# A change to a kernel

A Trainium2 kernel in raw Bass. Each change is traced through the code before it is run; then its result is given, and at the end why.

## The inputs

From the reference program:

~~~python
D_MODEL = 1024
BATCH = 1
SEQ = 256
DEPTH = 2
DEC_BATCH = 8
DEC_SEQ = 4
PAST_LEN = 256
PAGE_SIZE = 128
POOL_WIDTH = D_MODEL // 4
POOL_WINDOWS = (2, 4, 8, 16)
POOL_GROUPS = len(POOL_WINDOWS)
POOL_GROUP_WIDTH = POOL_WIDTH // POOL_GROUPS
POOL_BUF = max(POOL_WINDOWS) - 1
CONV_WIDTH = D_MODEL // 4
CONV_K = 31
CONV_BUF = CONV_K - 1
ATT_HEADS = 4
ATT_HEAD_DIM = D_MODEL // 8
ATT_WIDTH = ATT_HEADS * ATT_HEAD_DIM
ROT_DIM = ATT_HEAD_DIM // 4
ROPE_THETA = 500000.0
MOBA_BLOCK = 256
MOBA_TOPK = 3
MOBA_QUERY_ROWS = 128
MIX_WIDTH = POOL_WIDTH + CONV_WIDTH + ATT_WIDTH
IN_WIDTH = POOL_WIDTH + 2 * CONV_WIDTH + 3 * ATT_WIDTH
N_MEM = 256
MEM_HEADS = 4
MEM_HEAD_DIM = D_MODEL // MEM_HEADS
D_FF = ((8 * D_MODEL // 3 + 127) // 128) * 128
EPS = 1e-6
kernel_name = 'hybrid_pool_conv_moba_decoder_step'
~~~

The reference program's inputs, by name, type and shape:

~~~text
x_prompt: float32 [1, 256, 1024]
x_sample: float32 [8, 4, 1024]
cache_att_k: float32 [2, 20, 128, 4, 128]
cache_att_v: float32 [2, 20, 128, 4, 128]
cache_mem_k: float32 [2, 8, 256, 4, 256]
cache_mem_v: float32 [2, 8, 256, 4, 256]
state_pool: float32 [2, 8, 15, 256]
state_conv: float32 [2, 8, 30, 256]
page_table: int32 [8, 2]
mem_prompt: float32 [1, 256, 1024]
ln_ffn1: float32 [2, 1024]
w_ffn1_in: float32 [2, 1024, 5632]
w_ffn1_out: float32 [2, 2816, 1024]
ln_mix: float32 [2, 1024]
w_in: float32 [2, 1024, 2304]
pool_w: float32 [2, 4, 64, 64]
pool_scale: float32 [2, 256]
conv_dw_w: float32 [2, 31, 256]
conv_dw_b: float32 [2, 256]
conv_ln_g: float32 [2, 256]
conv_ln_b: float32 [2, 256]
conv_pw_w: float32 [2, 256, 256]
conv_pw_b: float32 [2, 256]
att_q_norm: float32 [2, 128]
att_k_norm: float32 [2, 128]
w_out: float32 [2, 1024, 1024]
ln_cross: float32 [2, 1024]
ln_mem: float32 [2, 1024]
w_cq: float32 [2, 1024, 1024]
w_ckv: float32 [2, 1024, 2048]
cq_norm: float32 [2, 256]
ck_norm: float32 [2, 256]
w_co: float32 [2, 1024, 1024]
ln_ffn2: float32 [2, 1024]
w_ffn2_in: float32 [2, 1024, 5632]
w_ffn2_out: float32 [2, 2816, 1024]
~~~

## The kernel

This version passes the check below. Parts that the changes do not touch are left out, as marked.

~~~python
from contextlib import ExitStack
import numpy as np
import concourse.bass as bass
from concourse import mybir
F32 = mybir.dt.float32
F32R = mybir.dt.float32r
I32 = mybir.dt.int32
ACT = mybir.ActivationFunctionType
ALU = mybir.AluOpType
AX = mybir.AxisListType
P = 128
D_MODEL, SEQ, DEPTH, SAMPLES, NEW, PAST, PAGE = 1024, 256, 2, 8, 4, 256, 128
TS = SAMPLES * NEW
T = SEQ + TS
KD = D_MODEL // P
D_FF = ((8 * D_MODEL // 3 + 127) // 128) * 128
KF = D_FF // P
POOL_W, CONV_W, HEADS, DH = 256, 256, 4, 128
ATT_W = HEADS * DH
WINDOWS = (2, 4, 8, 16)
PBUF, CONV_K = max(WINDOWS) - 1, 31
CBUF = CONV_K - 1
N_MEM, MDH = 256, 256
PAGES = PAST // PAGE
ROPE_DIM, THETA = DH // 4, 500000.0
EPS = 1e-6
MASKED = -1e30
PX = PBUF + SEQ + SAMPLES * (PBUF + NEW)
CX = CBUF + SEQ + SAMPLES * (CBUF + NEW)
ROWS = SAMPLES * HEADS * NEW
COLS = {}
# ... lines 32 to 35 left out
N_CONST = _at
PROWS = {}
# ... lines 38 to 43 left out
N_PROWS = _at
PARAMS_BY_POOL = ("conv_dw_w", "conv_dw_b", "conv_ln_g", "conv_ln_b", "conv_pw_b")
PARAMS_BY_ACT = tuple(_n for _n in PROWS if _n not in PARAMS_BY_POOL)
CX_ORDER = []
# ... lines 48 to 50 left out
MIX_ORDER = (["state_in"] + ["win"] * 6 + ["qk_stat", "win"] + ["qk_root"] * 4 + ["win"] + ["rope"] * 2 + ["att_k"] + ["rope"] * 2 + ["att_s", "att_k", "att_s"]
             + ["att_k"] * 2 + ["win"] + ["att_k"] * 2 + ["att_pt"] * 2 + ["att_k"] * 2 + ["tok"] * 3 + ["pool", "state_out"]
             + ["att_o"] * 2 + ["pw", "att_so"])
WIN_COLUMNS = (1, 2, 3, 4, 5, 6, 0, 7, 8)
UNITS, TURNS = {}, {}
# ... lines 56 to 65 left out
N_UNITS = _u
RING_UNITS = N_UNITS + N_UNITS % 2
N_TURNS = _t
assert N_TURNS % 2 == 0
ROPE_ORDER = (0, 2, 1, 3)
FIRST = 0
UNIT = 2048
OUT_PARTS = (8, 8, KF - 16)
def shape_constants():
    c = np.zeros((P, N_CONST), np.float32)
    def put(name, a):
        c[:a.shape[0], COLS[name][0]:COLS[name][0] + a.shape[1]] = a
# ... lines 78 to 86 left out
    inv, first = np.zeros((P, 2), np.float32), np.zeros((P, 2, max(WINDOWS)), np.float32)
    for g, win in enumerate(WINDOWS):
        rows = slice(64 * (g % 2), 64 * (g % 2) + 64)
# ... lines 90 to 101 left out
def trunk_kernel(nc, a, o):
    with ExitStack() as ctx:
        cursor = [nc.sbuf_base + (-nc.sbuf_base) % 64]
        def at(name, shape, dt, offset):
            return nc.alloc_sbuf_tensor_at(name, [P, *shape], dt, offset=offset)
        def region(n_elems):
            start = cursor[0]
            cursor[0] += 4 * n_elems
            cursor[0] += (-cursor[0]) % 32
            return start
        def sb(name, shape, dt=F32):
            return at(name, shape, dt, region(int(np.prod(shape))))
# ... lines 114 to 166 left out
        win_a = at("win_a", [PX], F32, kt_at + 8192)
        win_b = at("win_b", [PX], F32, kt_at + 8192 + 1696)
        win_c = at("win_c", [PX], F32, kt_at + 8192 + 2 * 1696)
# ... lines 170 to 177 left out
        def az(name, shape):
            start = zpos[0]
            zpos[0] += (4 * int(np.prod(shape)) + 31) // 32 * 32
            assert zpos[0] <= arena + 8 * KF * T, name
            return at(name, shape, F32, start)
# ... lines 183 to 187 left out
        pxt = az("pool_ext", [2, PX])
# ... lines 189 to 201 left out
        G = ctx.enter_context(nc.psum_tensor("pairs", [P, 2, 2, 512], F32))
        M = ctx.enter_context(nc.psum_tensor("fixed", [P, 4, 512], F32))
        SCORES, STAT, OUTS, NEWS = 0, 1, 2, 3
        def sem(name):
            return ctx.enter_context(nc.semaphore(name))
# ... lines 207 to 222 left out
        pooled, fresh_ready = sem("pooled"), sem("fresh_ready")
        kv_landed = [sem(f"kv_landed{i}") for i in range(4)]
        conv_new_done = sem("conv_new_done")
# ... lines 226 to 229 left out
        r_ready, pool_in, y_rounded = sem("r_ready"), sem("pool_in"), sem("y_rounded")
# ... lines 231 to 242 left out
        sp_passed, pool_passed, pe_passed = sem("sp_passed"), sem("pool_passed"), sem("pe_passed")
        x_sample_rows = mem_kt[0:TS, 1, 0:4, :].rearrange("p k c -> p (k c)")
        def cc(name, parts=P):
            return const[0:parts, COLS[name][0]:COLS[name][1]]
        ident = cc("ident")
        def par(L, name, k=0):
            r = PROWS[name][0] + k
            return prm_all[:, L, r:r + 1]
        def ap(t, offset, dims, parts=P, part0=0):
            full = t[part0:part0 + parts]
            return bass.AP(tensor=full.tensor, offset=full.offset + offset, ap=[[full.ap[0][0], parts], *dims])
        def into_row(h):
            at_h = COLS["pick"][0] + KD - 1 - h
            return const[:, at_h:at_h + KD]
        def from_row(h):
            return ap(const, COLS["ident"][0] + h, [[0, P]], KD)
        def conv_new(c):
            return cxt[:, c, CBUF + SEQ:].rearrange("p (b r) -> p b r", b=SAMPLES)
        sm = lambda i, n=1: small[:, i:i + n]
        eps = sm(0)
        def pool_diff(c):
            return pool_d[:, c, :]
        def diagonal(c):
            return ap(diag, c * SAMPLES * HEADS * TS, [[HEADS * TS + NEW, SAMPLES], [TS, HEADS], [1, NEW]])
        def spread_q(dve, att):
            for d in range(1 if att else 2):
                src = ap(z, (0 if att else d * T) + SEQ, [[NEW, SAMPLES], [T if att else 2 * T, HEADS], [1, NEW]])
                last = dve.tensor_copy(diagonal(d), src)
            last.then_inc(q_diag_ready, 1)
        def spread_p(dve):
            for c in range(2):
                ins = dve.tensor_copy(diagonal(c), M[:, SCORES, c * P:(c + 1) * P].rearrange("p (h b t) -> p b h t", h=HEADS, b=SAMPLES))
            return ins
        def head_rows(h):
            return slice(TS * h, TS * h + TS)
        def normalise_probs(dve, L, exp_sem, exp_value, tile, parts, done):
            dve.wait_ge(exp_sem, exp_value)
            dve.reciprocal(sm(48, 8), sm(24, 8))
            dve.drain()
            for h in range(HEADS):
                for c, s in enumerate(parts):
                    dve.tensor_scalar(tile[:, h, s], tile[:, h, s], sm(48 + 2 * h + c), None, ALU.mult).then_inc(done, 1)
        def raw_value(L, i, u):
            per_layer = RING_UNITS // 2 - (u % 2) * (RING_UNITS - N_UNITS)
            return 32 * (L * per_layer + i + u // 2 + 1)
        def half_value(L, i, u, half):
            return L * (2 * RING_UNITS) + i * 4 + (2 * u + half + 1)
        def half_inc(u, half):
            return 1 + (2 * (RING_UNITS - N_UNITS) if (u == N_UNITS - 1 and half) else 0)
        def turn_value(L, i, t):
            return L * N_TURNS + i * 2 + (t + 1)
        def passed(L, i, t):
            return turn_value(L, i, t) + 2
# ... lines 296 to 308 left out
        def chunks_of(u):
            for f in ("f1out", "f2out"):
                if UNITS[f] <= u < UNITS[f] + 12:
                    return OUT_PARTS[(u - UNITS[f]) % 3]
            return 8
        def kv_slot(n):
            return n % 2 + (2 if n >= SAMPLES and n % 4 >= 2 else 0)
        def by_act(mem, n):
            return not mem and (2 <= n < SAMPLES + 2 or n in (SAMPLES + 4, SAMPLES + 5))
        def kv_sem(mem, n):
            return act_landed[n % 2] if by_act(mem, n) else kv_landed[kv_slot(n)]
        def kv_value(L, mem, n):
            sizes = [(m, i, PAGES - (PAGES - 1) * m) for m in (False, True) for i in range(2 * SAMPLES) if kv_sem(m, i) is kv_sem(mem, n)]
            done = sum(size for m, i, size in sizes if (m, i) <= (mem, n))
            return L * (16 * sum(size for *_, size in sizes)) + 16 * done
        def page_numbers(eng, n):
            return [eng.value_load(pages[0:1, i:i + 1], min_val=0, max_val=a["cache_att_k"].shape[1] - 1)
                    for i in range((n % SAMPLES) * PAGES, (n % SAMPLES + 1) * PAGES)]
        def load_pages(eng, L, n, numbers):
            cache = a["cache_att_k"] if n < SAMPLES else a["cache_att_v"]
            tile = (att_v2 if kv_slot(n) >= 2 else att_kv)[:, n % 2]
            for c, which in enumerate(numbers):
                eng.dma_start(tile[:, c, :], cache[L, bass.ds(which, 1), :, :, :].rearrange("o p h d -> p (o h d)")
                              ).then_inc(kv_sem(False, n), 16)
        def load_params(eng, names, landed):
            for name in names:
                r, n = PROWS[name]
                src = a[name]
                if name == "conv_dw_w":
                    src = src.rearrange("l j (c p) -> (j c) l p", p=P)
                else:
                    src = src.rearrange("l (c p) -> c l p", p=P)
                eng.dma_start(param_rows[r:r + n, :, :], src).then_inc(landed, 16)
        block = ctx.enter_context(nc.Block())
        @block.sync
        def _(sp):
# ... lines 345 to 347 left out
            def load(L, i, u, src, nk=8, gates=False):
                sp.wait_ge(lo_ready, half_value(L, i, u, 1))
                sp.sem_inc(sp_passed, 1)
                dst = raw[:, u % 2, 0:nk * 256]
                if gates:
                    dst = dst.rearrange("p (k g c) -> p k g c", g=2, c=P)
                    for g in range(2):
                        sp.dma_start(dst[:, :, g, :], src[:, :, g, :]).then_inc(raw_landed[u % 2], 16)
                else:
                    sp.dma_start(dst.rearrange("p (k c) -> p k c", c=256), src).then_inc(raw_landed[u % 2], 32)
            def ffn_in(L, name, w):
                v = w.rearrange("l (k p) (g m c) -> l m p k g c", p=P, g=2, c=P)
                for j in range(2):
                    load(L, FIRST, UNITS[name] + j, v[L, j], gates=True)
                if L == 0 and name == "f1in":
                    sp.dma_start(const[:, P:], a["shape_constants"][:, P:]).then_inc(const_landed, 16)
                    sp.dma_start(rows_in[:, 1, :, :], a["mem_prompt"].rearrange("o (c p) d -> p (o c) d", p=P)).then_inc(mem_landed, 16)
                    sp.dma_start(pages[:, :], a["page_table"].rearrange("(o b) c -> o (b c)", o=1)).then_inc(pages_landed, 16)
                with sp.Fori(1, KF // 2) as i:
                    for j in range(2):
                        load(L, i, UNITS[name] + j, v[L, i * 2 + j], gates=True)
            def ffn_out(L, name, w):
                v = w.rearrange("l (k p) (m c) -> l m p k c", p=P, c=256)
                for m in range(4):
                    for n, nk in enumerate(OUT_PARTS):
                        load(L, 0, UNITS[name] + 3 * m + n, v[L, m, :, 8 * n:8 * n + nk, :], nk)
            def square(L, name, w, order):
                v = w.rearrange("l (k p) (m c) -> l m p k c", p=P, c=256)
                for n, m in enumerate(order):
                    load(L, 0, UNITS[name] + n, v[L, m])
# ... lines 378 to 387 left out
            for m in range(4):
                s = slice(2 * m * P, 2 * (m + 1) * P)
                sp.wait_ge(rows_ready, m + 1)
                sp.dma_start(o["y_prompt"].rearrange("o (c p) d -> p (o c) d", p=P)[:, :, s], y_rows[:, 0:2, s]).then_inc(final_landed, 16)
                sp.wait_ge(sample_rows_ready, m + 1)
                sp.dma_start(o["y_sample"].rearrange("b t d -> (b t) d")[:, s], y_rows[0:TS, 2, s]).then_inc(final_landed, 16)
            sp.wait_ge(final_landed, 128)
        @block.gpsimd
        def _(pool):
            pool.memset(ones[:, :], 1.0).then_inc(fills_done, 1)
            pool.memset(eps, EPS).then_inc(fills_done, 1)
            pool.memset(diag[:, :, :, :], 0.0).then_inc(fills_done, 1)
            pool.memset(pool_w[:, :, :], 0.0).then_inc(fills_done, 1)
            load_params(pool, PARAMS_BY_POOL, rows_landed)
            pool.dma_start(o["s_pool"][:, :, 0:PBUF - NEW, :], a["state_pool"][:, :, NEW:PBUF, :]).then_inc(carry_landed, 16)
            pool.dma_start(o["s_conv"][:, :, 0:CBUF - NEW, :], a["state_conv"][:, :, NEW:CBUF, :]).then_inc(carry_landed, 16)
            pool.wait_ge(pages_landed, 16)
            pool.wait_ge(fills_done, 4)
            pool.wait_ge(start_taken, 6)
            pool.wait_ge(const_landed, 16)
            def pooling(c):
                def add(out, a, b):
                    return pool.tensor_tensor(out, a, b, ALU.add)
                e = pxt[:, c, :]
                low, high = slice(0, 64), slice(64, P)
                inv = cc("inv_win")[:, c:c + 1]
                first = cc("inv_first").rearrange("p (c t) -> p c t", c=2)[:, c, :]
                w, w0 = slice(PBUF, PX), slice(PBUF, PBUF + max(WINDOWS))
                add(win_a[:, 1:], e[:, 1:], e[:, :-1])
                pool.drain()
                if c == 0:
                    sums = win_a, win_b
                    add(win_b[high, 3:], win_a[high, 3:], win_a[high, 1:-2])
                else:
                    sums = win_c, win_a
                    add(win_b[:, 3:], win_a[:, 3:], win_a[:, 1:-2])
                    pool.drain()
                    add(win_c[:, 7:], win_b[:, 7:], win_b[:, 3:-4])
                    pool.drain()
                    add(win_a[high, 15:], win_c[high, 15:], win_c[high, 7:-8])
                pool.drain()
                for g, s in zip(sums, (low, high)):
                    pool.tensor_scalar(pool_diff(c)[s, w], g[s, w], inv[s, :], None, ALU.mult)
                pool.drain()
                for g, s in zip(sums, (low, high)):
                    pool.tensor_tensor(pool_diff(c)[s, w0], g[s, w0], first[s, :], ALU.mult)
                pool.drain()
                ins = pool.tensor_tensor(pool_diff(c)[:, w], pool_diff(c)[:, w], e[:, w], ALU.subtract)
                pool.drain()
                return ins
            for L in range(DEPTH):
                pool.wait_ge(mixer_idle, L + 1)
                for g in range(4):
                    s = slice(64 * (g % 2), 64 * (g % 2) + 64)
                    pool.dma_start(pool_w[s, g // 2, s], a["pool_w"][L, g]).then_inc(mixer_params, 16)
                pool.dma_start(pw_w[:, :, :], a["conv_pw_w"][L].rearrange("(k p) c -> p k c", p=P)).then_inc(mixer_params, 16)
                pool.dma_start(ck_gain[:, :], a["ck_norm"][L].partition_broadcast(P)).then_inc(mixer_params, 16)
                pool.dma_start(pool_rows[0:120, :], a["state_pool"][L].rearrange("b r c -> (b r) c")).then_inc(states_in, 16)
                pool.dma_start(conv_rows[0:120, :, :], a["state_conv"][L].rearrange("(n b) r c -> (b r) n c", n=2)).then_inc(states_in, 16)
                for n in range(2):
                    load_pages(pool, L, n, page_numbers(pool, n))
                pool.wait_ge(pool_in, L + 1)
                pool.sem_inc(pool_passed, 1)
                for c in range(2):
                    pooling(c)
                pool.sem_inc(pooled, 1)
                for c in range(2):
                    windows = ap(cxt, c * CX + CBUF + SEQ, [[CBUF + NEW, SAMPLES], [1, NEW], [1, CONV_K]])
                    taps = ap(prm_all, L * N_PROWS + PROWS["conv_dw_w"][0] + c, [[0, SAMPLES], [0, NEW], [2, CONV_K]])
                    products = ap(tap_products, 0, [[NEW * CONV_K, SAMPLES], [CONV_K, NEW], [1, CONV_K]])
                    pool.tensor_tensor(products, windows, taps, ALU.mult)
                    pool.drain()
                    left = CONV_K
                    while left > 1:
                        half = (left + 1) // 2
                        first = ap(tap_products, 0, [[CONV_K, TS], [1, left - half]])
                        pool.tensor_tensor(first, first, ap(tap_products, half, [[CONV_K, TS], [1, left - half]]), ALU.add)
                        pool.drain()
                        left = half
                    pool.tensor_scalar(conv_acc[:, c, SEQ:T], ap(tap_products, 0, [[CONV_K, TS]]), par(L, "conv_dw_b", c), None, ALU.add)
                    pool.drain()
                pool.sem_inc(conv_new_done, 1)
                for b in (2, 3, 6, 7):
                    numbers = page_numbers(pool, b)
                    if b < 4:
                        pool.wait_ge(score_done, L * (2 * SAMPLES) + SAMPLES)
                    else:
                        pool.wait_ge(v_used, L * (2 * SAMPLES) + b - 4 + 1)
                    pool.sem_inc(pool_passed, 1)
                    load_pages(pool, L, SAMPLES + b, numbers)
                pool.wait_ge(acc_free, passed(L, 0, TURNS["state_out"][0]))
                for name, tile in (("att_k", k_tok), ("att_v", v_tok)):
                    pool.dma_start(o["p_" + name][L].rearrange("o (c p) h d -> p (o c) (h d)", p=P), tile[:, 0:2, :]).then_inc(out_landed, 16)
                    pool.dma_start(o["s_" + name][L].rearrange("b t h d -> (b t) (h d)"), tile[0:TS, 2, :]).then_inc(out_landed, 16)
                pool.dma_start(o["s_pool"][L][:, PBUF - NEW:PBUF, :], sstate[0:TS, 0:POOL_W]).then_inc(out_landed, 16)
                pool.dma_start(o["s_conv"][L][:, CBUF - NEW:CBUF, :], sstate[0:TS, POOL_W:]).then_inc(out_landed, 16)
                pool.dma_start(o["p_pool"][L, 0], pstate[0:PBUF, 0, :]).then_inc(out_landed, 16)
                pool.dma_start(o["p_conv"][L, 0], pstate[0:CBUF, 1, :]).then_inc(out_landed, 16)
                pool.wait_ge(out_landed, L * 160 + 128)
                pool.sem_inc(tiles_free, 1)
                pool.wait_ge(conv_silu, L + 1)
                for n in range(2 * SAMPLES):
# ... lines 490 to 496 left out
                    else:
                        pool.wait_ge(v_used, L * (2 * SAMPLES) + SAMPLES + b - 4 + 1)
                    pool.sem_inc(pool_passed, 1)
                    cache = a["cache_mem_k"] if b < 0 else a["cache_mem_v"]
                    tile = (mem_v2 if kv_slot(n) >= 2 else mem_kv)[:, n % 2]
# ... lines 502 to 506 left out
                pool.wait_ge(out_landed, L * 160 + 160)
                pool.sem_inc(tiles_free, 1)
            pool.wait_ge(carry_landed, 32)
        @block.scalar
        def _(act):
            def copy(out, in_):
                return act.activation(out, in_, ACT.Copy)
            def split(L, i, u, base=0):
                n = chunks_of(u) * 128
                act.wait_ge(raw_landed[u % 2], raw_value(L, i, u))
                kind, n_before = release(u)
                if kind == "turn":
                    act.wait_ge(acc_ready, passed(L, i, n_before))
                else:
                    act.wait_ge(unit_used, L * 16 + n_before + 1)
                for half in range(2):
                    s = slice(half * n, half * n + n)
                    copy(w_hi[:, u % 2, s], raw[:, u % 2, s]).then_inc(hi_ready, half_inc(u, half))
            NORMS = ("ln_ffn1", "ln_mix", "ln_cross", "ln_ffn2")
            def norm_in(L, n, m):
                if n == 0 and L == 0:
                    act.wait_ge(start_taken, 6)
                elif n == 0:
                    act.wait_ge(acc_free, passed(L - 1, 0, TURNS["f2out"][m]))
                else:
                    act.wait_ge(acc_free, passed(L, 0, TURNS[("", "f1out", "wout", "co")[n]][m]))
                for k in (2 * m, 2 * m + 1):
                    act.activation(h_hi[:, k, :], x[:, k, :], ACT.Copy, scale=par(L, NORMS[n], k)).then_inc(x_rounded, 1)
                act.activation(x_squares[:, 2 * m:2 * m + 2, :], x[:, 2 * m:2 * m + 2, :], ACT.Square).then_inc(sq_ready, 1)
            def norm_root(L, n):
                act.wait_ge(stat_ready, L * 4 + n + 1)
                act.activation(norm_r[:, :], M[:, STAT, 0:T], ACT.Sqrt, bias=eps, scale=1.0 / D_MODEL).then_inc(root_ready, 1)
            def ffn(L, first, fin, fout):
                u0 = UNITS[fin]
                def pair_in(i):
                    for j in range(2):
                        split(L, i, u0 + j + 1)
                        if i is FIRST and j == 0:
                            norm_root(L, 3 * first)
                        act.wait_ge(gate_scaled, L * (2 * KF) + i * 2 + (first * KF + j + 1))
                        act.activation(gate_up[:, 0, :], gate_up[:, 0, :], ACT.Silu).then_inc(silu_ready, 1)
                pair_in(FIRST)
# ... lines 549 to 564 left out
            def memory_squares():
                act.wait_ge(mem_landed, 16)
                for c in range(2):
                    act.activation(mem_squares[:, c, :], rows_in[:, 1, c, :], ACT.Square, accum_out=sm(1 + c))
                act.drain()
                act.activation(sm(3, 2), sm(1, 2), ACT.Sqrt, bias=eps, scale=1.0 / D_MODEL).then_inc(mem_sq, 1)
# ... lines 571 to 578 left out
                def key_half(L, t, n, out):
                    act.wait_ge(acc_ready, passed(L, 0, t))
                    copy(out, G[:, t % 2, 0, :]).then_inc(kt_half, 1)
# ... lines 582 to 595 left out
                def prompt_exp(h):
                    act.wait_ge(p_bias, L * 2 + 1)
                    for c, s in ((0, slice(0, 128)), (1, slice(128, 384))):
                        act.activation(probs[:, h, s], probs[:, h, s], ACT.Exp, bias=sm(16 + 2 * h + c), scale=DH ** -0.5,
                                       accum_out=sm(24 + 2 * h + c)).then_inc(p_exp, 1)
# ... lines 601 to 713 left out
        def _(dve):
            def tt(out, in0, in1, op):
                return dve.tensor_tensor(out, in0, in1, op)
            def stt(out, in0, scalar, in1, op0, op1):
                return dve.scalar_tensor_tensor(out, in0, scalar, in1, op0, op1)
            def split(L, i, u):
                n = chunks_of(u) * 128
                for half in range(2):
                    s = slice(half * n, half * n + n)
                    dve.wait_ge(hi_ready, half_value(L, i, u, half))
                    tt(w_lo[:, u % 2, s], raw[:, u % 2, s], w_hi[:, u % 2, s].bitcast(F32), ALU.subtract
                       ).then_inc(lo_ready, half_inc(u, half))
            def hi_lo(items, done, first_step=None):
                n = len(items)
                for k in range(n + 2):
# ... lines 729 to 738 left out
            NORMS = ("ln_ffn1", "ln_mix", "ln_cross", "ln_ffn2")
            def norm_in(L, n, m):
                for k in (2 * m, 2 * m + 1):
                    dve.wait_ge(x_rounded, L * 32 + 8 * n + k + 1)
                    stt(h_lo[:, k, :], x[:, k, :], par(L, NORMS[n], k), h_hi[:, k, :].bitcast(F32), ALU.mult, ALU.subtract).then_inc(h_ready, 1)
                if m > 0:
                    dve.wait_ge(sq_ready, L * 16 + 4 * n + m + 1)
                    ins = tt(x_squares[:, 0:2, :], x_squares[:, 0:2, :], x_squares[:, 2 * m:2 * m + 2, :], ALU.add)
                    if m == 3:
                        ins.then_inc(sq_summed, 1)
                    else:
                        dve.drain()
            def norm_root(L, n):
                dve.wait_ge(root_ready, L * 4 + n + 1)
                dve.reciprocal(norm_r[:, :], norm_r[:, :])
                dve.drain()
            def scaled(out, in_):
                return tt(out, in_, ap(norm_r, 0, [[0, 2], [1, T]]), ALU.mult)
            def free(ins):
                return ins.then_inc(acc_free, 1)
            def acc(L, t, i=0):
                dve.wait_ge(acc_ready, passed(L, i, t))
                return G[:, t % 2, :, :]
            def residual(L, t, m, scale):
                pair = acc(L, t)
                free(stt(x[:, 2 * m:2 * m + 2, :], pair[:, :, 0:T], scale, x[:, 2 * m:2 * m + 2, :], ALU.mult, ALU.add))
            def ffn(L, which, fin, fout):
                u0, t0 = UNITS[fin], TURNS[fin][0]
                def pair_in(i):
                    for j in range(2):
# ... lines 769 to 781 left out
                        dve.drain()
                        tt(lo, gate_up[:, 1, :], hi.bitcast(F32), ALU.subtract).then_inc(g_ready, 1)
                pair_in(FIRST)
                with dve.Fori(1, KF // 2) as i:
# ... lines 786 to 807 left out
            def memory_scaled():
                dve.wait_ge(mem_sq, 1)
                dve.reciprocal(sm(3, 2), sm(3, 2))
                dve.drain()
                for c in range(2):
                    dve.tensor_scalar(rows_in[:, 1, c, :], rows_in[:, 1, c, :], sm(3 + c), None, ALU.mult).then_inc(mem_norm, 1)
            def memory_taken():
                for n in range(4):
                    dve.wait_ge(mem_turned, n + 1)
                    dve.tensor_copy(mem_t[:, 2 * n:2 * n + 2, :], M[:, n, :].rearrange("p (k t) -> p k t", k=2)).then_inc(mem_taken, 1)
            def final_rows(m):
                dve.wait_ge(final_turned, m + 1)
                dve.tensor_copy(y_rows[:, 0:2, 2 * m * P:2 * (m + 1) * P], M[:, 2 * (m % 2), :].rearrange("p (c d) -> p c d", c=2)
                                ).then_inc(rows_ready, 1)
            dve.sem_inc(acc_free, 2)
            dve.sem_inc(lo_ready, 4)
            dve.sem_inc(mixer_idle, 1)
            for n in range(6):
                dve.wait_ge(start_turned, n + 1)
# ... lines 827 to 835 left out
            for L in range(DEPTH):
# ... lines 837 to 841 left out
                dve.wait_ge(const_landed, 16)
                dve.memset(pxt[:, :, 0:PBUF], 0.0)
                dve.memset(cxt[:, :, 0:CBUF], 0.0)
                def pool_new(c):
                    return pxt[:, c, PBUF + SEQ:].rearrange("p (b r) -> p b r", b=SAMPLES)
                pair = acc(L, TURNS["state_in"][0])
                for c in range(2):
                    for half in range(2):
                        dve.tensor_copy(conv_new(c)[:, 4 * half:4 * half + 4, 0:CBUF],
                                        pair[:, 0, 240 * c + 120 * half:240 * c + 120 * half + 120].rearrange("p (b r) -> p b r", b=4))
                    last = dve.tensor_copy(pool_new(c)[:, :, 0:PBUF], pair[:, 1, 120 * c:120 * c + 120].rearrange("p (b r) -> p b r", b=SAMPLES))
                free(last)
                def taps(j0, j1):
                    for j in range(j0, j1):
                        w = PROWS["conv_dw_w"][0] + 2 * j
                        for c in range(2):
                            out, src = conv_acc[:, c, 0:SEQ], cxt[:, c, j:j + SEQ]
                            if j == 0:
                                dve.tensor_scalar(out, src, prm_all[:, L, w + c:w + c + 1], par(L, "conv_dw_b", c), ALU.mult, ALU.add)
                            else:
                                stt(out, src, prm_all[:, L, w + c:w + c + 1], out, ALU.mult, ALU.add)
                        dve.drain()
                def win(n, j0=0, j1=0):
                    split(L, 0, UNITS["win"] + n + 1)
                    if n == 0:
                        norm_root(L, 1)
                    dve.drain()
                    taps(j0, j1)
                    if n == 8:
                        dve.wait_ge(acc_free, passed(L, 0, TURNS["win"][n] - 1))
                    return acc(L, TURNS["win"][n])
                free(scaled(conv_a[:, :, :], win(0)[:, :, 0:T]))
                free(scaled(conv_gate[:, :, :], win(1)[:, :, 0:T]))
                dve.drain()
                dve.sem_inc(gate_in, 1)
                free(scaled(z[:, 0:2, :], win(2)[:, :, 0:T]))
                dve.wait_ge(gate_ready, L + 1)
                tt(cxt[:, :, CBUF:CBUF + SEQ], conv_a[:, :, 0:SEQ], conv_gate[:, :, 0:SEQ], ALU.mult)
                tt(fresh[:, 2:4, :], conv_a[:, :, SEQ:T], conv_gate[:, :, SEQ:T], ALU.mult)
                dve.drain()
                for c in range(2):
                    last = dve.tensor_copy(conv_new(c)[:, :, CBUF:], fresh[:, 2 + c, :].rearrange("p (b t) -> p b t", b=SAMPLES))
                last.then_inc(fresh_ready, 1)
                for n in range(3, 6):
                    free(scaled(z[:, 2 * n - 4:2 * n - 2, :], win(n, 3 * n - 9, 3 * n - 6)[:, :, 0:T]))
                taps(9, 12)
                dve.wait_ge(rq_ready, L * 2 + 1)
                acc(L, TURNS["qk_stat"][0])
                dve.reciprocal(qk_rms[0:KD, :], qk_rms[0:KD, :]).then_inc(r_ready, 1)
                free(dve.drain())
                pair = win(6)
                tt(pxt[:, :, PBUF:PBUF + SEQ], pair[:, :, 0:SEQ], ap(norm_r, 0, [[0, 2], [1, SEQ]]), ALU.mult)
                free(tt(fresh[:, 0:2, :], pair[:, :, SEQ:T], ap(norm_r, SEQ, [[0, 2], [1, TS]]), ALU.mult))
                dve.drain()
                for c in range(2):
                    dve.tensor_copy(pool_new(c)[:, :, PBUF:], fresh[:, c, :].rearrange("p (b t) -> p b t", b=SAMPLES))
                dve.drain()
                dve.sem_inc(pool_in, 1)
                for j in range(4):
                    pair = acc(L, TURNS["qk_root"][j])
                    stt(z[:, 2 * j:2 * j + 2, :], z[:, 2 * j:2 * j + 2, :], par(L, "att_q_norm" if j < 2 else "att_k_norm"), pair[:, :, 0:T],
                        ALU.mult, ALU.mult).then_inc(z_normed, 1)
                    free(dve.drain())
                    if j < 3:
                        taps(12 + j, 13 + j)
                free(scaled(v_t[:, 0:2, :], win(7, 15, 19)[:, :, 0:T]))
                for place, j in enumerate(ROPE_ORDER):
                    if place == 2:
                        dve.wait_ge(acc_free, passed(L, 0, TURNS["att_k"][0]))
                        dve.sem_inc(dve_passed, 1)
                    pair = acc(L, TURNS["rope"][place])
                    turned = z[0:ROPE_DIM, 2 * j:2 * j + 2, :]
                    cos2 = ap(const, COLS["cos"][0], [[0, 2], [1, T]], ROPE_DIM)
                    sin2 = ap(const, COLS["sin"][0], [[0, 2], [1, T]], ROPE_DIM)
                    free(tt(rope_tmp[0:ROPE_DIM, :, :], pair[0:ROPE_DIM, :, 0:T], sin2, ALU.mult))
                    tt(turned, turned, cos2, ALU.mult)
                    dve.drain()
                    tt(turned, turned, rope_tmp[0:ROPE_DIM, :, :], ALU.add).then_inc(z_done, 1)
                    dve.drain()
                spread_q(dve, att=True)
                for j in range(2):
                    if j == 1:
                        dve.wait_ge(acc_free, passed(L, 0, TURNS["att_k"][1]))
                        dve.sem_inc(dve_passed, 1)
                    pair = acc(L, TURNS["att_s"][j])
                    blocks = pair.rearrange("p e (n c) -> p e n c", n=2)[:, :, :, 0:P]
                    causal4 = ap(const, COLS["causal"][0], [[0, 2], [0, 2], [1, P]])
                    out = ap(probs, 2 * j * 384, [[384, 2], [256, 2], [1, P]])
                    tt(out, blocks, causal4, ALU.add)
                    free(dve.tensor_copy(probs[:, 2 * j:2 * j + 2, P:2 * P], pair[:, :, P:2 * P]))
                dve.drain()
                peak = small[:, 72:80].rearrange("p (h c) -> p h c", c=2)
                dve.tensor_reduce(peak[:, :, 0], probs[:, :, 0:P], AX.X, ALU.max, negate=True)
                dve.tensor_reduce(peak[:, :, 1], probs[:, :, P:384], AX.X, ALU.max, negate=True)
                dve.drain()
                dve.tensor_scalar(sm(16, 8), sm(72, 8), DH ** -0.5, None, ALU.mult).then_inc(p_bias, 2)
                taps(19, 27)
                free(scaled(v_t[:, 2:4, :], win(8)[:, :, 0:T]))
                normalise_probs(dve, L, p_exp, L * 16 + 8, probs, (slice(0, P), slice(P, 384)), p_probs)
                dve.wait_ge(acc_free, passed(L, 0, TURNS["att_k"][5]))
                dve.sem_inc(dve_passed, 1)
                for j in range(2):
                    pair = acc(L, TURNS["att_pt"][j])
                    free(dve.tensor_copy(probs_t[:, 2 * j:2 * j + 2, :], pair[:, :, 0:384]))
                taps(27, CONV_K)
                dve.sem_inc(conv_done, 1)
                dve.wait_ge(news_done, L + 1)
                dve.wait_ge(score_done, L * (2 * SAMPLES) + SAMPLES)
                dve.tensor_copy(sprobs[:, 0:PAST], M[:, SCORES, 0:PAST])
                tt(sprobs[:, PAST:], M[:, NEWS, 0:TS], cc("own"), ALU.add)
                dve.drain()
                dve.tensor_reduce(sm(64), sprobs[:, :], AX.X, ALU.max, negate=True)
                dve.drain()
                dve.tensor_scalar(sm(5), sm(64), DH ** -0.5, None, ALU.mult).then_inc(s_bias, 1)
                dve.wait_ge(acc_free, passed(L, 0, TURNS["att_k"][SAMPLES - 1]))
                dve.sem_inc(dve_passed, 1)
                for c in range(3):
                    n = P if c < 2 else TS
                    pair = acc(L, TURNS["tok"][c])
                    dve.tensor_copy(k_tok[0:n, c, :], pair[0:n, 0, :])
                    last = dve.tensor_copy(v_tok[0:n, c, :], pair[0:n, 1, :])
                    free(last)
                    if c == 0:
                        dve.wait_ge(s_exp, L * 2 + 1)
                        dve.reciprocal(sm(7), sm(6))
                        dve.drain()
                        dve.tensor_scalar(sprobs[:, :], sprobs[:, :], sm(7), None, ALU.mult).then_inc(s_probs, 1)
                dve.wait_ge(ln_sum, L + 1)
                for c in range(2):
                    last = stt(conv_acc[:, c, :], M[:, STAT, 0:T], -1.0 / CONV_W, conv_acc[:, c, :], ALU.mult, ALU.add)
                last.then_inc(ln_centred, 1)
                dve.wait_ge(s_turned, L * 2 + 1)
# ... lines 974 to 977 left out
                for c in range(2):
                    last = stt(y_lo[:, c, :], pair[:, c, 0:T], par(L, "pool_scale", c), y_hi[:, c, :].bitcast(F32), ALU.mult, ALU.subtract
                               ).then_inc(y_ready, 1)
                free(dve.drain())
                pair = acc(L, TURNS["state_out"][0])
                dve.tensor_copy(sstate[0:TS, :], pair[0:TS, 0, :])
                dve.tensor_copy(pstate[0:PBUF, 0, :], pair[0:PBUF, 1, 0:256])
                free(dve.tensor_copy(pstate[0:CBUF, 1, :], pair[0:CBUF, 1, 256:512]))
                dve.wait_ge(ln_root, L + 1)
                dve.reciprocal(norm_r[:, :], norm_r[:, :])
                dve.drain()
                for c in range(2):
                    last = stt(conv_acc[:, c, :], conv_acc[:, c, :], par(L, "conv_ln_g", c), norm_r[:, :], ALU.mult, ALU.mult)
                last.then_inc(ln_out, 1)
                for j in range(2):
                    pair = acc(L, TURNS["att_o"][j])
                    s = slice(4 + 2 * j, 6 + 2 * j)
                    dve.tensor_copy(y_hi[:, s, 0:SEQ], pair[:, :, 0:SEQ])
                    dve.drain()
                    free(tt(y_lo[:, s, 0:SEQ], pair[:, :, 0:SEQ], y_hi[:, s, 0:SEQ].bitcast(F32), ALU.subtract))
                pair = acc(L, TURNS["pw"][0])
                dve.wait_ge(y_rounded, L * 4 + 4)
# ... lines 1000 to 1008 left out
                dve.drain()
                tt(lo, new, hi.bitcast(F32), ALU.subtract).then_inc(y_ready, 1)
                free(dve.drain())
                for n in range(4):
# ... lines 1013 to 1029 left out
                def ckv_out(n):
                    pair = acc(L, TURNS["ckv"][n])
                    if n < HEADS:
                        dve.wait_ge(mk_sq, L * 8 + 2 * n + 2)
                        free(dve.tensor_copy(mk[:, :, n * MDH:(n + 1) * MDH], pair[:, :, 0:MDH]))
                    else:
                        free(dve.tensor_copy(mv[:, :, (n - HEADS) * MDH:(n - HEADS + 1) * MDH], pair[:, :, 0:MDH]))
# ... lines 1037 to 1066 left out
                for c in range(2):
                    for h in range(HEADS):
                        s = slice(h * MDH, (h + 1) * MDH)
                        stt(mk[:, c, s], mk[:, c, s], sm(56 + 4 * c + h), ck_gain[:, :], ALU.mult, ALU.mult).then_inc(mk_ready, 1)
                ckv_out(4)
                dve.wait_ge(score_done, L * 16 + 2 * SAMPLES)
                dve.tensor_reduce(sm(64), M[:, SCORES, 0:N_MEM], AX.X, ALU.max, negate=True)
                dve.drain()
                dve.tensor_scalar(sm(5), sm(64), MDH ** -0.5, None, ALU.mult).then_inc(s_bias, 1)
                dve.wait_ge(s_exp, L * 2 + 2)
                dve.reciprocal(sm(7), sm(6))
                dve.drain()
                dve.tensor_scalar(cx_sprobs[:, :], cx_sprobs[:, :], sm(7), None, ALU.mult).then_inc(s_probs, 1)
                split(L, 0, UNITS["ckv"] + 6)
                ckv_out(5)
# ... lines 1082 to 1089 left out
                for j in range(2):
# ... lines 1091 to 1093 left out
                    dve.drain()
                    dve.tensor_scalar(sm(16 + 4 * j, 4), sm(72 + 4 * j, 4), MDH ** -0.5, None, ALU.mult).then_inc(cx_bias, 1)
                for j in range(2):
                    dve.wait_ge(p_exp, L * 16 + 8 + 4 * j + 4)
                    free(dve.reciprocal(sm(48 + 4 * j, 4), sm(24 + 4 * j, 4)))
                dve.drain()
                for h in range(HEADS):
                    for c in range(2):
                        s = slice(256 * c, 256 * c + 256)
                        dve.tensor_scalar(cx_probs[:, h, s], cx_probs[:, h, s], sm(48 + 2 * h + c), None, ALU.mult).then_inc(p_probs, 1)
                split(L, 0, UNITS["co"])
                ckv_out(7)
# ... lines 1106 to 1131 left out
        def _(pe):
            def mm(out, lhsT, rhs, start=True, stop=True, **kw):
                return pe.matmul(out, lhsT, rhs, start=start, stop=stop, **kw)
            def take(L, t, i=0):
                pe.wait_ge(acc_free, turn_value(L, i, t))
                return G[:, t % 2, :, :]
            def unit(L, i, u, pair, rhs, first=True, last=True, nk=8, k0=0, tokens=T, wait=None):
                for k in range(nk):
                    if k % (nk // 2) == 0:
                        pe.wait_ge(lo_ready, half_value(L, i, u, k // (nk // 2)) + 4)
                    if wait is not None:
                        wait(k0 + k)
                    r_hi, r_lo = rhs(k0 + k)
# ... lines 1145 to 1151 left out
            def norm(L, n):
                pe.wait_ge(sq_summed, L * 4 + n + 1)
                for k in range(2):
                    ins = mm(M[:, STAT, 0:T], ones[:, :], x_squares[:, k, :], k == 0, k == 1)
                ins.then_inc(stat_ready, 1)
            def h(k):
                return h_hi[:, k, :], h_lo[:, k, :]
            def h_wait(L, n):
                return lambda k: pe.wait_ge(h_ready, L * 32 + 8 * n + k + 1)
            def ffn(L, which, n, fin, fout):
                def pair_in(i):
                    for j in range(2):
                        pair = take(L, TURNS[fin][j], i)
                        unit(L, i, UNITS[fin] + j, pair, h, wait=h_wait(L, n))
                        if i is FIRST and j == 0:
                            norm(L, n)
# ... lines 1168 to 1170 left out
                for m in range(4):
                    pair = take(L, TURNS[fout][m])
                    for q, nk in enumerate(OUT_PARTS):
                        unit(L, 0, UNITS[fout] + 3 * m + q, pair, lambda k: (g_hi[:, k, :], g_lo[:, k, :]),
                                   q == 0, q == 2, nk, 8 * q,
                                   wait=(lambda k: pe.wait_ge(g_ready, L * (2 * KF) + which * KF + k + 1)) if m == 0 else None)
                        if q == 0 and m > 0 and fout == "f2out" and L + 1 == DEPTH:
                            final_turn(L, m - 1)
# ... lines 1179 to 1182 left out
            def turn(out, in_, n=P):
                return pe.transpose(out, in_, ident[0:n, 0:n])
            def memory_turn():
                pe.wait_ge(mem_norm, 2)
                for n in range(4):
                    for e in range(2):
                        for c in range(2):
                            ins = turn(M[:, n, 256 * e + P * c:256 * e + P * c + P], rows_in[:, 1, c, (2 * n + e) * P:(2 * n + e + 1) * P])
                    ins.then_inc(mem_turned, 1)
            def final_turn(L, m):
                pe.wait_ge(acc_free, passed(L, 0, TURNS["f2out"][m]))
                if m > 1:
                    pe.wait_ge(rows_ready, m - 1)
                    pe.wait_ge(sample_rows_ready, m - 1)
                for c in range(3):
                    n = P if c < 2 else TS
                    for e in range(2):
                        at_e = (c % 2) * 2 * P + e * P
                        ins = turn(M[0:n, 2 * (m % 2) + c // 2, at_e:at_e + P], x[:, 2 * m + e, c * P:c * P + n])
                ins.then_inc(final_turned, 1)
# ... lines 1203 to 1224 left out
            for L in range(DEPTH):
# ... lines 1226 to 1234 left out
                def win(n):
                    pair = take(L, TURNS["win"][n])
                    unit(L, 0, UNITS["win"] + n, pair, h, wait=h_wait(L, 1))
                    if n == 0:
                        norm(L, 1)
                def att_scores(b):
                    pe.wait_ge(kt_whole, L * SAMPLES + b + 1)
                    for hd in range(HEADS):
                        ins = mm(M[head_rows(hd), SCORES, 0:PAST], diag[:, 0, b * HEADS + hd, :], att_kt[:, b % 2, hd, :],
                                 b == 0, b == SAMPLES - 1, skip_group_check=True)
                    ins.then_inc(score_done, 1)
                def att_turned(b):
                    pair = take(L, TURNS["att_k"][b])
                    pe.wait_ge(kv_sem(False, b), kv_value(L, False, b))
                    for hd in range(HEADS):
                        for c in range(PAGES):
                            col = 256 * (hd % 2) + P * c
                            ins = turn(pair[:, hd // 2, col:col + P], att_kv[:, b % 2, c, hd * P:(hd + 1) * P])
                    ins.then_inc(acc_ready, 1)
                def att_keys(b):
                    att_scores(b)
                    att_turned(b + 2)
# ... lines 1257 to 1320 left out
                pe.wait_ge(conv_done, L + 1)
                pe.wait_ge(conv_new_done, L + 1)
                for c in range(2):
                    ins = mm(M[:, STAT, 0:T], ones[:, :], conv_acc[:, c, :], c == 0, c == 1)
# ... lines 1325 to 1329 left out
                pair = take(L, TURNS["pool"][0])
                pe.wait_ge(pooled, L + 1)
                pe.wait_ge(mixer_params, L * 96 + 96)
                for c in range(2):
# ... lines 1334 to 1338 left out
                pair = take(L, TURNS["state_out"][0])
                pe.wait_ge(fresh_ready, L + 1)
                for k in range(4):
                    turn(pair[0:TS, 0, k * P:(k + 1) * P], fresh[:, k, :])
# ... lines 1343 to 1355 left out
                def att_values(b):
                    n = SAMPLES + b
                    tile = att_v2 if b % 4 >= 2 else att_kv
                    pe.wait_ge(kv_sem(False, n), kv_value(L, False, n))
                    for c in range(PAGES):
                        for hd in range(HEADS):
                            ins = mm(M[head_rows(hd), OUTS, 0:DH], diag[:, c, b * HEADS + hd, :], tile[:, b % 2, c, hd * DH:(hd + 1) * DH],
                                     False, b == SAMPLES - 1 and c == PAGES - 1, skip_group_check=True)
                    ins.then_inc(v_used, 1)
# ... lines 1365 to 1387 left out
                def y(k):
                    return y_hi[:, k, :], y_lo[:, k, :]
# ... lines 1390 to 1412 left out
                def mem_keys(b):
                    pe.wait_ge(kv_sem(True, b), kv_value(L, True, b))
                    for half in range(2):
                        pair = take(L, TURNS["mem_k"][2 * b + half])
                        for q in range(4):
                            for c in range(2):
                                hd = 4 * half + q
                                col = 256 * (q % 2) + P * c
                                ins = turn(pair[:, q // 2, col:col + P], mem_kv[:, b % 2, c, hd * P:(hd + 1) * P])
                        ins.then_inc(acc_ready, 1)
                def mem_scores(b):
                    pe.wait_ge(acc_free, passed(L, 0, TURNS["mem_k"][2 * b + 1]))
                    for d in range(2):
                        for hd in range(HEADS):
                            ins = mm(M[head_rows(hd), SCORES, 0:N_MEM], diag[:, d, b * HEADS + hd, :], mem_kt[:, b % 2, 2 * hd + d, :],
                                     b == 0 and d == 0, b == SAMPLES - 1 and d == 1, skip_group_check=True)
                    ins.then_inc(score_done, 1)
                def mem_values(b):
                    n = SAMPLES + b
                    tile = mem_v2 if b % 4 >= 2 else mem_kv
                    pe.wait_ge(kv_sem(True, n), kv_value(L, True, n))
                    for c in range(2):
                        for hd in range(HEADS):
                            ins = mm(M[head_rows(hd), OUTS, 0:MDH], diag[:, c, b * HEADS + hd, :], tile[:, b % 2, c, hd * MDH:(hd + 1) * MDH],
                                     b == 0 and c == 0, b == SAMPLES - 1 and c == 1, skip_group_check=True)
                    ins.then_inc(v_used, 1)
# ... lines 1439 to 1527 left out
_OUTS = {
# ... lines 1529 to 1535 left out
def kernel(**inputs):
# ... lines 1537 to 1543 left out
    ins = {key[3:]: nc.dram_tensor(key, a.shape, _mybir.dt.from_np(a.dtype), kind="ExternalInput").ap() for key, a in arrays.items()}
    outs = {name: nc.dram_tensor(f"out_{name}", shape, _mybir.dt.float32, kind="ExternalOutput").ap() for name, shape in _OUTS.items()}
# ... lines 1546 to 1549 left out
~~~

## The check

Each version is built for the chip and then run in the instruction-level simulator with its race detector on. The run must end, and the outputs must be finite and agree with the reference within bounds. A version can fail by a data race, a semaphore race, a deadlock, NaN or inf, wrong values, a read of memory that it has not written, or a refusal by the build. The simulator fills memory that was never written with NaN and refuses most reads of bytes that still belong to an earlier tile.

## Change 1, to the kernel above

~~~diff
--- before.py
+++ after.py
@@ -405,36 +405,6 @@
             pool.wait_ge(fills_done, 4)
             pool.wait_ge(start_taken, 6)
             pool.wait_ge(const_landed, 16)
-            def pooling(c):
-                def add(out, a, b):
-                    return pool.tensor_tensor(out, a, b, ALU.add)
-                e = pxt[:, c, :]
-                low, high = slice(0, 64), slice(64, P)
-                inv = cc("inv_win")[:, c:c + 1]
-                first = cc("inv_first").rearrange("p (c t) -> p c t", c=2)[:, c, :]
-                w, w0 = slice(PBUF, PX), slice(PBUF, PBUF + max(WINDOWS))
-                add(win_a[:, 1:], e[:, 1:], e[:, :-1])
-                pool.drain()
-                if c == 0:
-                    sums = win_a, win_b
-                    add(win_b[high, 3:], win_a[high, 3:], win_a[high, 1:-2])
-                else:
-                    sums = win_c, win_a
-                    add(win_b[:, 3:], win_a[:, 3:], win_a[:, 1:-2])
-                    pool.drain()
-                    add(win_c[:, 7:], win_b[:, 7:], win_b[:, 3:-4])
-                    pool.drain()
-                    add(win_a[high, 15:], win_c[high, 15:], win_c[high, 7:-8])
-                pool.drain()
-                for g, s in zip(sums, (low, high)):
-                    pool.tensor_scalar(pool_diff(c)[s, w], g[s, w], inv[s, :], None, ALU.mult)
-                pool.drain()
-                for g, s in zip(sums, (low, high)):
-                    pool.tensor_tensor(pool_diff(c)[s, w0], g[s, w0], first[s, :], ALU.mult)
-                pool.drain()
-                ins = pool.tensor_tensor(pool_diff(c)[:, w], pool_diff(c)[:, w], e[:, w], ALU.subtract)
-                pool.drain()
-                return ins
             for L in range(DEPTH):
                 pool.wait_ge(mixer_idle, L + 1)
                 for g in range(4):
@@ -446,11 +416,7 @@
                 pool.dma_start(conv_rows[0:120, :, :], a["state_conv"][L].rearrange("(n b) r c -> (b r) n c", n=2)).then_inc(states_in, 16)
                 for n in range(2):
                     load_pages(pool, L, n, page_numbers(pool, n))
-                pool.wait_ge(pool_in, L + 1)
-                pool.sem_inc(pool_passed, 1)
-                for c in range(2):
-                    pooling(c)
-                pool.sem_inc(pooled, 1)
+                pool.wait_ge(fresh_ready, L + 1)
                 for c in range(2):
                     windows = ap(cxt, c * CX + CBUF + SEQ, [[CBUF + NEW, SAMPLES], [1, NEW], [1, CONV_K]])
                     taps = ap(prm_all, L * N_PROWS + PROWS["conv_dw_w"][0] + c, [[0, SAMPLES], [0, NEW], [2, CONV_K]])
@@ -861,6 +827,35 @@
                             else:
                                 stt(out, src, prm_all[:, L, w + c:w + c + 1], out, ALU.mult, ALU.add)
                         dve.drain()
+                def pooling(c):
+                    e = pxt[:, c, :]
+                    low, high = slice(0, 64), slice(64, P)
+                    inv = cc("inv_win")[:, c:c + 1]
+                    first = cc("inv_first").rearrange("p (c t) -> p c t", c=2)[:, c, :]
+                    w, w0 = slice(PBUF, PX), slice(PBUF, PBUF + max(WINDOWS))
+                    dve.drain()
+                    tt(win_a[:, 1:], e[:, 1:], e[:, :-1], ALU.add)
+                    dve.drain()
+                    if c == 0:
+                        sums = win_a, win_b
+                        tt(win_b[high, 3:], win_a[high, 3:], win_a[high, 1:-2], ALU.add)
+                    else:
+                        sums = win_c, win_a
+                        tt(win_b[:, 3:], win_a[:, 3:], win_a[:, 1:-2], ALU.add)
+                        dve.drain()
+                        tt(win_c[:, 7:], win_b[:, 7:], win_b[:, 3:-4], ALU.add)
+                        dve.drain()
+                        tt(win_a[high, 15:], win_c[high, 15:], win_c[high, 7:-8], ALU.add)
+                    dve.drain()
+                    for g, rows in zip(sums, (low, high)):
+                        stt(pool_diff(c)[rows, w], g[rows, w], inv[rows, :], e[rows, w], ALU.mult, ALU.subtract)
+                    dve.drain()
+                    for g, rows in zip(sums, (low, high)):
+                        tt(g[rows, w0], g[rows, w0], first[rows, :], ALU.mult)
+                    dve.drain()
+                    for g, rows in zip(sums, (low, high)):
+                        ins = tt(pool_diff(c)[rows, w0], g[rows, w0], e[rows, w0], ALU.subtract)
+                    return ins
                 def win(n, j0=0, j1=0):
                     split(L, 0, UNITS["win"] + n + 1)
                     if n == 0:
@@ -896,7 +891,6 @@
                 for c in range(2):
                     dve.tensor_copy(pool_new(c)[:, :, PBUF:], fresh[:, c, :].rearrange("p (b t) -> p b t", b=SAMPLES))
                 dve.drain()
-                dve.sem_inc(pool_in, 1)
                 for j in range(4):
                     pair = acc(L, TURNS["qk_root"][j])
                     stt(z[:, 2 * j:2 * j + 2, :], z[:, 2 * j:2 * j + 2, :], par(L, "att_q_norm" if j < 2 else "att_k_norm"), pair[:, :, 0:T],
@@ -935,15 +929,18 @@
                 dve.tensor_reduce(peak[:, :, 1], probs[:, :, P:384], AX.X, ALU.max, negate=True)
                 dve.drain()
                 dve.tensor_scalar(sm(16, 8), sm(72, 8), DH ** -0.5, None, ALU.mult).then_inc(p_bias, 2)
-                taps(19, 27)
+                taps(19, 23)
                 free(scaled(v_t[:, 2:4, :], win(8)[:, :, 0:T]))
                 normalise_probs(dve, L, p_exp, L * 16 + 8, probs, (slice(0, P), slice(P, 384)), p_probs)
+                dve.wait_ge(conv_new_done, L + 1)
+                pooling(0)
                 dve.wait_ge(acc_free, passed(L, 0, TURNS["att_k"][5]))
                 dve.sem_inc(dve_passed, 1)
                 for j in range(2):
                     pair = acc(L, TURNS["att_pt"][j])
                     free(dve.tensor_copy(probs_t[:, 2 * j:2 * j + 2, :], pair[:, :, 0:384]))
-                taps(27, CONV_K)
+                pooling(1).then_inc(pooled, 1)
+                taps(23, CONV_K)
                 dve.sem_inc(conv_done, 1)
                 dve.wait_ge(news_done, L + 1)
                 dve.wait_ge(score_done, L * (2 * SAMPLES) + SAMPLES)
~~~

### Trace

1. Hunks in order.
- Hunk 1 removes `pooling` from the Pool block (`pxt`, `win_a/b/c`, `pool_d`, constants).
- Hunk 2 replaces `wait_ge(pool_in)`, `sem_inc(pool_passed, 1)`, two `pooling` calls and `sem_inc(pooled, 1)` with `pool.wait_ge(fresh_ready, L + 1)`.
- Hunk 3 adds `pooling` on DVE. It fuses the multiply and subtract into one `stt`, and scales `g[rows, w0]` in place.
- Hunk 4 removes `dve.sem_inc(pool_in, 1)`.
- Hunk 5 splits the taps at 23 in place of 27, and adds `dve.wait_ge(conv_new_done, L + 1)`, `pooling(0)` and `pooling(1).then_inc(pooled, 1)`.

2. Semaphore counts.
- `pool_in` loses its increment and its one printed wait together.
- `pooled` still gets one increment a layer. PE's `wait_ge(pooled, L + 1)` needs 1, then 2, and gets them.
- `pool_passed` loses one increment a layer. No printed line waits on it.
- `fresh_ready` rises once a layer and reads 1, then 2. It now has two waiters, Pool and PE. The value 2 needs DVE in layer 1, past `taps` and `conv_done`, so neither wait is ambiguous on the printed lines.

3. Does the Pool convolution still see its inputs?
- It reads `cxt` from `CBUF + SEQ` = 286 onward.
- DVE writes the state part by the copies into `conv_new(c)[..., 0:CBUF]`. It writes the new part by the two copies whose last carries `then_inc(fresh_ready, 1)`.
- Drains lie between the state copies and that increment, inside `win`. The Trainium skill, "PSUM — Partial Sum Buffer", states that the VectorE queue is strict FIFO, that engine-attached updates fire on completion, and that a drain waits for the engine to go idle.
- The c = 0 copy has no increment of its own and is covered by queue order behind the c = 1 copy.
- `prm_all` was read by DVE (`par` in `norm_in`) earlier in the same chain. These reads are ordered.

4. What did the later start at `pool_in` also order?
- Pool writes `tap_products` and `conv_acc[:, c, SEQ:T]`, columns 256 to 287. DVE's taps write `conv_acc[:, c, 0:SEQ]`, which are disjoint columns.
- Between `fresh_ready` and the old `pool_in` point, DVE writes `z[:, 2:8]`, `qk_rms`, `pxt` and `fresh[:, 0:2]`.
- The last reads of `conv_a` and `conv_gate` by the two `tt` products are drained before `fresh_ready`, so an alias onto those two is covered on the DVE side.
- The placement of `tap_products`, `conv_acc`, `qk_rms` and `pool_d` lies in lines 114 to 201, which are left out. No overlap can be read from the printed lines.

5. Why the new wait on `conv_new_done`, and can it hang?
- Pool formerly ran `pooling`, which ended with a drain, and then the convolution, so the two could share scratch. DVE's `pooling(0)` now waits until the convolution has drained and incremented, which closes such sharing in that order.
- Pool reaches that increment through `mixer_idle`, the loads of `page_numbers` and `fresh_ready`, and both semaphores are raised before DVE gets to the wait. There is no cycle.
- In layer 1 Pool must also pass the tail of layer 0 (`conv_silu`, `v_used`, `out_landed`). Those depend on layer 0 work of other engines, which does not need DVE in layer 1.

6. Can the later `pooled` hang PE?
- In `MIX_ORDER`, "pool" follows the three "tok" turns, which follow "att_pt" and two "att_k".
- DVE raises `pooled` just after freeing both "att_pt" pairs, before it serves "tok". PE cannot need it earlier.
- DVE's `pooling` has no wait inside it. The added time only delays DVE's later increments, `acc_free` among them.

7. Does moving the writes of `win_a/b/c` later collide with anything?
- They sit at `kt_at + 8192`, 1696 bytes apart. PX = 15 + 256 + 8 × 19 = 423 floats = 1692 bytes, which rounds to 1696 and agrees with the constant.
- The three tiles end at 8192 + 3392 + 1692 = 13276.
- `att_kt[:, b % 2, hd, :]` holds 2 × 4 × 256 floats = 8192 bytes. `mem_kt` holds 2 × 8 × 256 floats = 16384 bytes. The offset 8192 clears a tile of the first size, so PE's `att_scores` reads stay below `win_a` if `att_kt` starts at `kt_at`. That definition is left out.
- `mem_kt` is filled from the "mem_k" turns. These come after PE's `pooled` wait, so they follow the last read of the window tiles.
- `x_sample_rows` is a start-up use, ahead of `start_taken`.
- `pool_d` is now written after `p_probs` and around "att_pt". Its neighbours in the arena are not printed.

8. Are all reads of written bytes?
- `pxt` is written by the same engine (memset, state copy, `tt`, new copy), and a drain follows.
- For c = 0, `win_a[1:]` and `win_b[high, 3:]` are written. The reads start at column 15, low rows from `win_a` and high rows from `win_b`.
- For c = 1, `win_a[1:]` is rewritten, then `win_b[3:]`. `win_c[7:]` reads `win_b[3:419]`, 416 elements against 416. `win_a[high, 15:]` reads `win_c[7:415]`, 408 against 408.
- The in-place scaling from c = 0 is overwritten before it is reused, so no stale value is carried over.

9. Are the values the same?
- The old result was `g*inv - e` on columns 15 to 422, with columns 15 to 30 replaced by `g*first - e`.
- In the new code the `stt` gives `(g*inv) - e`. Then `g[w0] *= first`, and `pool_diff[w0] = g - e` overwrites those columns. The results are equal.
- The taps cover 0 to 14 unchanged, 15 to 18 in `win(7, 15, 19)`, then 19 to 22 and 23 to 30. That is all 31 taps, in order.

10. Same-engine hazards.
- The Trainium skill, "VectorE: DVE Perf Modes", warns that a same-engine read-after-write is unsafe without a fence.
- Each dependent step has `dve.drain()` before it. The instructions inside each `zip` loop touch different rows.
- `pooling(0)` ends without a drain. The next DVE work is the `probs_t` copies from PSUM, and `pooling(1)` opens with a drain before it rewrites `win_a`.
- `pooled` rides on the high-row `tt`. The low-row `tt` precedes it in the FIFO with no drain. This is the same reliance as in step 3.
- `taps(23, ...)` after `pooling(1)` touches only `conv_acc` and `cxt`, and its last tap drains before `conv_done`.

11. Legality.
- The same VectorE page says the back end refuses `tensor_tensor` and `scalar_tensor_tensor` when the SBUF inputs, pointer scalar included, start at different partitions.
- `g[rows]`, `inv[rows]`, `e[rows]` and `first[rows]` all start at 0 or all at 64. All are fp32 SBUF operands.
- No space is added, and no PSUM bank is touched.

12. Weighing.
- No printed line yields a certain fault: counts match, values match, operands are legal and no wait cycle forms.
- The remaining risk is a data race through arena sharing that is not printed. It could come from the earlier Pool writes to `tap_products` and `conv_acc`, or from the later writes to `pool_d`.
- The riskiest new access is DVE's write of the window tiles and `pool_d` beside Pool's scratch. `dve.wait_ge(conv_new_done, L + 1)` closes it in front, and PE's `wait_ge(pooled, L + 1)` closes it behind.
- The forecast is a pass, with a data race as the likeliest alternative.

Verdict before the run: it passes the check (chance of passing: 62 in 100).

### Result

The version passed the check. It also gave the right result on a Trainium2 chip.

## Why change 1 passed

A near version failed with a data race:

~~~text
RaceCondition: Single-core race (core 0)
WRITE(win_a_96) without proper synchronization with prior op READ(win_a_96) which is DVE instruction #328, but this WRITE is only synchronized with DVE instructions through #327.
Prior Instruction I-3540 : DVE TensorTensor out=[dt.float32@pool_diff_111_set+15:[[846, 64], [1, 16]]] in=[dt.float32@win_a_96_set+15:[[423, 64], [1, 16]], dt.float32@pool_ext_109_set+15:[[846, 64], [1, 16]]] op=AluOpType.subtract 
Current Instruction I-3548 : DVE TensorTensor out=[dt.float32@win_a_96_set+1:[[423, 128], [1, 422]]] in=[dt.float32@pool_ext_109_set+424:[[846, 128], [1, 422]], dt.float32@pool_ext_109_set+423:[[846, 128], [1, 422]]] op=AluOpType.add 
~~~

From that version to this one:

~~~diff
--- before.py
+++ after.py
@@ -834,4 +834,5 @@
                     first = cc("inv_first").rearrange("p (c t) -> p c t", c=2)[:, c, :]
                     w, w0 = slice(PBUF, PX), slice(PBUF, PBUF + max(WINDOWS))
+                    dve.drain()
                     tt(win_a[:, 1:], e[:, 1:], e[:, :-1], ALU.add)
                     dve.drain()
~~~

The tightest place is the reuse of `win_a` between the two calls of `pooling` on DVE. For c = 0, `sums = win_a, win_b`, so the last loop's low-row `tt(pool_diff(c)[rows, w0], g[rows, w0], e[rows, w0], ALU.subtract)` reads `win_a`: I-3540, 64 partitions, 16 columns from offset 15. `pooling(1)` then begins with `tt(win_a[:, 1:], e[:, 1:], e[:, :-1], ALU.add)`: I-3548, 422 columns, its inputs at offsets 424 and 423 = PX marking c = 1. No drain ends the new `pooling`, so in the near version the write was ordered only through DVE #327 while the read was #328. The `dve.drain()` at the head of `pooling` closes this. The kernel before the change was already protected by the `pool.drain()` between its last read of `win_a`, the `g[s, w0]` product, and the final subtract.

The rule comes from the message: a DVE write needs a fence after an earlier DVE instruction's read of the same bytes, even though both are on one engine. The Trainium skill, "VectorE: DVE Perf Modes", warns only of read-after-write and says one intervening op removes it. Here the high-row `tt` and two `probs_t` copies intervene and the detector still objects, so it is stricter than the page. The near version on a chip: not run.

Values hold because `stt` gives `g*inv - e` and columns 15 to 30 are then overwritten with `g*first - e`.

The trace in hindsight. No step that carries the verdict is found false. Two details are incomplete: step 4's list of DVE writes omits `w_lo`, which `split` writes inside `win`, and in step 10 `taps` also reads `prm_all`. Step 10 decided it: "`pooling(1)` opens with a drain before it rewrites `win_a`". It cited the read-after-write warning, while this hazard is write-after-read. Step 12 ranked `conv_new_done` as the closing line of the riskiest access; the near run points to the opening drain, and a version without that wait was not run. Steps 4, 5 and 7 rested on left-out lines: the placement of `tap_products`, `pool_d` and `att_kt`, the order of the "mem_k" turns, the use of `x_sample_rows`. Step 2 could not see a wait on `pool_passed`. The pass settles for the check that these raise no race or hang, and that `pooled` on the last `tt` suffices.

To carry over. When a routine that reuses scratch tiles moves to another engine or is rewritten, compare its trailing drain with the old one, and check that a drain, or a wait that covers the read, stands between one call's last read of a tile and the next call's first write. The race detector does not take DVE queue order or intervening instructions as that fence.
